# A change to a kernel

A Trainium2 kernel in Tile. Each change is traced through the code before it is run; then its result is given, and at the end why.

## The reference

~~~python
import numpy as np
def setup_inputs():
    batch, m, k, h, n = 16, 512, 768, 3072, 768
    return {
        "x": np.random.randn(batch, m, k).astype(np.float32),
        "w1": np.random.randn(k, h).astype(np.float32),
        "b1": np.random.randn(h).astype(np.float32),
        "w2": np.random.randn(h, n).astype(np.float32),
    }
def reference(x: np.ndarray, w1: np.ndarray, b1: np.ndarray,
              w2: np.ndarray) -> np.ndarray:
    y = np.matmul(x, w1) + b1
    y = np.maximum(y, 0)
    return np.matmul(y, w2).astype(np.float32)
import numpy as _np_drawn
_drawn = setup_inputs
def setup_inputs():
    _np_drawn.random.seed(7499854)
    return _drawn()
~~~

## The kernel

This version passes the check below.

~~~python
from contextlib import ExitStack
import concourse.bass as bass
import concourse.tile as tile
from concourse import bass_utils, mybir
from concourse._compat import with_exitstack
from concourse.masks import make_identity
FP32 = mybir.dt.float32
BF16 = mybir.dt.bfloat16
@with_exitstack
def kernel_body(
    ctx: ExitStack,
    tc: tile.TileContext,
    x: bass.AP,
    w1: bass.AP,
    b1: bass.AP,
    w2: bass.AP,
    out: bass.AP,
):
    nc = tc.nc
    P = 128
    xf = x.flatten_outer_dims()
    of = out.flatten_outer_dims()
    M, K = xf.shape
    K2, H = w1.shape
    H2, N = w2.shape
    assert K2 == K and H2 == H
    KS = K // P
    HS = H // P
    M_BLK = 512
    MSUB = M_BLK // P
    NBLK = M // M_BLK
    NF = 384
    NH = N // NF
    const_pool = ctx.enter_context(tc.tile_pool(name="const", bufs=1))
    w1_sb = const_pool.tile([P, KS, H], BF16)
    w2_sb = const_pool.tile([P, HS, N], BF16)
    b1_sb = const_pool.tile([P, HS], FP32)
    ident = const_pool.tile([P, P], BF16)
    make_identity(nc, ident)
    xload_pool = ctx.enter_context(tc.tile_pool(name="xload", bufs=8))
    xt_pool = ctx.enter_context(tc.tile_pool(name="xt", bufs=3))
    yt_pool = ctx.enter_context(tc.tile_pool(name="yt", bufs=2))
    osb_pool = ctx.enter_context(tc.tile_pool(name="osb", bufs=6))
    tr_psum = ctx.enter_context(tc.tile_pool(name="trps", bufs=2, space=bass.MemoryType.PSUM))
    mm1_psum = ctx.enter_context(tc.tile_pool(name="mm1ps", bufs=2, space=bass.MemoryType.PSUM))
    mm2_psum = ctx.enter_context(tc.tile_pool(name="mm2ps", bufs=4, space=bass.MemoryType.PSUM))
    w1r = w1.rearrange("(ko ki) h -> ki ko h", ki=P)
    def load_xblock(blk):
        m0 = blk * M_BLK
        xls = []
        for ms in range(MSUB):
            xl = xload_pool.tile([P, K], BF16, name="xl")
            nc.gpsimd.dma_start(
                out=xl, in_=xf[m0 + ms * P: m0 + (ms + 1) * P, :])
            xls.append(xl)
        return xls
    def transpose_xblock(xls):
        xt = xt_pool.tile([P, KS, M_BLK], BF16, name="xt")
        for ms in range(MSUB):
            trp = tr_psum.tile([P, KS, P], BF16, name="trp")
            for k in range(KS):
                nc.tensor.transpose(trp[:, k, :],
                                    xls[ms][:, k * P:(k + 1) * P], ident)
            nc.vector.tensor_copy(out=xt[:, :, ms * P:(ms + 1) * P], in_=trp)
        return xt
    def load_w1(ht0, ht1):
        for ht in range(ht0, ht1):
            nc.gpsimd.dma_start(out=w1_sb[:, :, ht * P:(ht + 1) * P],
                                in_=w1r[:, :, ht * P:(ht + 1) * P])
    def load_w2(h0, h1):
        for h in range(h0, h1):
            nc.gpsimd.dma_start(out=w2_sb[:, h, :],
                                in_=w2[h * P:(h + 1) * P, :])
    def mm1(xt):
        yt = yt_pool.tile([P, HS, M_BLK], BF16, name="yt")
        for ht in range(HS):
            ps = mm1_psum.tile([P, M_BLK], FP32, name="mm1p")
            for k in range(KS):
                nc.tensor.matmul(ps,
                                 lhsT=w1_sb[:, k, ht * P:(ht + 1) * P],
                                 rhs=xt[:, k, :],
                                 start=(k == 0), stop=(k == KS - 1))
            nc.scalar.activation(out=yt[:, ht, :], in_=ps,
                                 func=mybir.ActivationFunctionType.Relu,
                                 bias=b1_sb[:, ht:ht + 1])
        return yt
    def mm2(blk, yt):
        m0 = blk * M_BLK
        for ms in range(MSUB):
            osb = osb_pool.tile([P, N], FP32, name="osb")
            pss = [mm2_psum.tile([P, NF], FP32, tag="mm2", name="mm2p")
                   for _ in range(NH)]
            for h in range(HS):
                for j in range(NH):
                    nc.tensor.matmul(pss[j],
                                     lhsT=yt[:, h, ms * P:(ms + 1) * P],
                                     rhs=w2_sb[:, h, j * NF:(j + 1) * NF],
                                     start=(h == 0), stop=(h == HS - 1))
            for j in range(NH):
                nc.vector.tensor_copy(out=osb[:, j * NF:(j + 1) * NF],
                                      in_=pss[j])
            nc.sync.dma_start(out=of[m0 + ms * P: m0 + (ms + 1) * P, :],
                              in_=osb)
    xls0 = load_xblock(0)
    nc.sync.dma_start(out=b1_sb, in_=b1.rearrange("(t p) -> p t", p=P))
    load_w1(0, 6)
    xls1 = load_xblock(1)
    load_w1(6, HS)
    load_w2(0, HS)
    xls_next = [xls0, xls1]
    for blk in range(NBLK):
        xls = xls_next.pop(0)
        xt = transpose_xblock(xls)
        if blk + 2 < NBLK:
            xls_next.append(load_xblock(blk + 2))
        yt = mm1(xt)
        mm2(blk, yt)
_INS = ['x', 'w1', 'b1', 'w2']
_OUTS = [((16, 512, 768), 'float32')]
def kernel(**inputs):
    import numpy as _np
    import concourse.bacc as _bacc
    import concourse.tile as _tile
    from concourse import mybir as _mybir
    from concourse.bass_utils import run_bass_kernel_spmd as _run
    nc = _bacc.Bacc("TRN2", target_bir_lowering=False, num_devices=1)
    arrays, args = {}, []
    for name in _INS:
        a = _np.ascontiguousarray(inputs[name])
        if a.dtype.kind in "iu":
            a = a.astype(_np.int64)
        arrays[f"in_{name}_dram"] = a
        args.append(nc.dram_tensor(f"in_{name}_dram", a.shape, _mybir.dt.from_np(a.dtype), kind="ExternalInput").ap())
    for i, (shape, dtype) in enumerate(_OUTS):
        dt = _mybir.dt.from_np(_np.dtype(dtype))
        args.append(nc.dram_tensor(f"out_{i}_dram", shape, dt, kind="ExternalOutput").ap())
    with _tile.TileContext(nc) as tc:
        kernel_body(tc, *args)
    r = _run(nc, [arrays], core_ids=[0])
    got = tuple(r.results[0][f"out_{i}_dram"] for i in range(len(_OUTS)))
    return got[0]
~~~

## The check

Each version is built for the chip and then run in the instruction-level simulator with its race detector on. The run must end, and the outputs must be finite and agree with the reference within bounds. A version can fail by a data race, a semaphore race, a deadlock, NaN or inf, wrong values, a read of memory that it has not written, or a refusal by the build. The simulator fills memory that was never written with NaN and refuses most reads of bytes that still belong to an earlier tile. Tile gives a tile its slot at its first write; tiles of one tag take their slots in the order in which the code first writes them, while other ready work may be reordered; a deadlock over slots is found when the kernel is built.

## Change 1, to the kernel above

~~~diff
--- before.py
+++ after.py
@@ -5,7 +5,434 @@
 from concourse._compat import with_exitstack
 from concourse.masks import make_identity
 FP32 = mybir.dt.float32
+FP16 = mybir.dt.float16
 BF16 = mybir.dt.bfloat16
+I32 = mybir.dt.int32
+ALU = mybir.AluOpType
+ACTF = mybir.ActivationFunctionType
+AX = mybir.AxisListType
+PSUM = bass.MemoryType.PSUM
+P = 128
+YS = 1.0 / 16.0
+X_HI, W1_HI, W2_HI, B_HI = 10.0, 12.0, 4096.0, 60000.0
+X_LO, W1_LO, W2_LO = 0.125, 0.125, 2.0 ** -6
+def general_path(ctx, tc, xf, w1, b1, w2, of):
+    nc = tc.nc
+    M, K = xf.shape
+    H, N = w2.shape
+    KS, HS, MB = K // P, H // P, 512
+    NF = N // 2
+    const = ctx.enter_context(tc.tile_pool(name="gconst", bufs=1))
+    w1_sb = const.tile([P, KS, H], BF16, name="gw1")
+    w2_sb = const.tile([P, HS, N], BF16, name="gw2")
+    b1_sb = const.tile([P, HS], FP32, name="gb1")
+    ident = const.tile([P, P], BF16, name="gident")
+    make_identity(nc, ident)
+    nc.sync.dma_start(out=b1_sb, in_=b1.rearrange("(t p) -> p t", p=P))
+    nc.gpsimd.dma_start(out=w1_sb, in_=w1.rearrange("(t p) h -> p t h", p=P))
+    nc.gpsimd.dma_start(out=w2_sb, in_=w2.rearrange("(t p) n -> p t n", p=P))
+    xl_pool = ctx.enter_context(tc.tile_pool(name="gxl", bufs=2))
+    xt_pool = ctx.enter_context(tc.tile_pool(name="gxt", bufs=2))
+    yt_pool = ctx.enter_context(tc.tile_pool(name="gyt", bufs=2))
+    o_pool = ctx.enter_context(tc.tile_pool(name="go", bufs=4))
+    ps_t = ctx.enter_context(tc.tile_pool(name="gpt", bufs=2, space=PSUM))
+    ps_1 = ctx.enter_context(tc.tile_pool(name="gp1", bufs=2, space=PSUM))
+    ps_2 = ctx.enter_context(tc.tile_pool(name="gp2", bufs=4, space=PSUM))
+    for m0 in range(0, M, MB):
+        xt = xt_pool.tile([P, KS, MB], BF16, name="gxt")
+        for r in range(0, MB, P):
+            xl = xl_pool.tile([P, K], BF16, name="gxl")
+            nc.gpsimd.dma_start(out=xl, in_=xf[m0 + r:m0 + r + P, :])
+            pt = ps_t.tile([P, KS, P], BF16, name="gpt")
+            for k in range(KS):
+                nc.tensor.transpose(pt[:, k, :], xl[:, k * P:(k + 1) * P], ident)
+            nc.vector.tensor_copy(out=xt[:, :, r:r + P], in_=pt)
+        yt = yt_pool.tile([P, HS, MB], BF16, name="gyt")
+        for h in range(HS):
+            ps = ps_1.tile([P, MB], FP32, name="gp1")
+            for k in range(KS):
+                nc.tensor.matmul(ps, lhsT=w1_sb[:, k, h * P:(h + 1) * P],
+                                 rhs=xt[:, k, :], start=(k == 0), stop=(k == KS - 1))
+            nc.scalar.activation(out=yt[:, h, :], in_=ps, func=ACTF.Relu,
+                                 bias=b1_sb[:, h:h + 1])
+        for r in range(0, MB, P):
+            o = o_pool.tile([P, N], FP32, name="go")
+            for j in range(2):
+                ps = ps_2.tile([P, NF], FP32, name="gp2")
+                for h in range(HS):
+                    nc.tensor.matmul(ps, lhsT=yt[:, h, r:r + P],
+                                     rhs=w2_sb[:, h, j * NF:(j + 1) * NF],
+                                     start=(h == 0), stop=(h == HS - 1))
+                nc.vector.tensor_copy(out=o[:, j * NF:(j + 1) * NF], in_=ps)
+            nc.sync.dma_start(out=of[m0 + r:m0 + r + P, :], in_=o)
+class Strassen:
+    B11, B21, B12, B22, T2, T3, T4 = range(7)
+    T1 = B12
+    A11, A12, A22, A21, S1, S2, S4 = range(7)
+    S3 = A21
+    NCH, TP, MH = 2, 6, 512
+    def __init__(self, ctx, tc, xf, w1, b1, w2, of):
+        self.tc, self.nc = tc, tc.nc
+        self.xf, self.w1, self.b1, self.w2, self.of = xf, w1, b1, w2, of
+        self.M, self.K = xf.shape
+        self.H, self.N = w2.shape
+        self.NH = self.N // 2
+        self.NSB = self.M // (2 * self.MH)
+        self.NIT = self.NCH * self.NSB
+        assert self.K == 6 * P and self.H == self.NCH * 2 * self.TP * P
+        def pool(name, bufs, **kw):
+            return ctx.enter_context(tc.tile_pool(name=name, bufs=bufs, **kw))
+        self.const = pool("const", 1)
+        self.wpool = pool("w", 1)
+        self.xnat_pool = pool("xnat", 2)
+        self.xt_pool = pool("xt", 2)
+        self.xs_pool = pool("xs", 2)
+        self.y_pool = pool("y", self.TP + 3)
+        self.s_pool = pool("s", 2)
+        self.o_pool = pool("o", 2)
+        self.pa = pool("pa", 3, space=PSUM)
+        self.pb = pool("pb", 2, space=PSUM)
+        self.pc = pool("pc", 3, space=PSUM)
+        self.w1s = [None] * self.TP
+        self.w2s = [None] * self.TP
+        self.x = {}
+        self.y = {}
+        self.nstat = 0
+    def constants(self):
+        nc = self.nc
+        HS = self.H // P
+        self.ident = self.const.tile([P, P], FP16, name="ident")
+        make_identity(nc, self.ident)
+        self.b1_sb = self.const.tile([P, HS], FP32, name="b1_sb")
+        nc.sync.dma_start(out=self.b1_sb, in_=self.b1.rearrange("(t p) -> p t", p=P))
+        self.b1y = self.const.tile([P, HS], FP32, name="b1y")
+        nc.vector.tensor_scalar(out=self.b1y, in0=self.b1_sb, scalar1=YS, scalar2=None,
+                                op0=ALU.mult)
+        self.xstat = self.const.tile([P, self.M // P], FP32, name="xstat")
+        self.w1stat = self.const.tile([P, self.NCH * self.TP], FP32, name="w1stat")
+        self.w2stat = self.const.tile([P, self.NCH * self.TP], FP32, name="w2stat")
+    def load_w1(self, c, t):
+        nc = self.nc
+        w = self.wpool.tile([P, 7, 3, P], FP16, name=f"w1s{t}")
+        self.w1s[t] = w
+        w1r = self.w1.rearrange("(k p) h -> p k h", p=P)
+        for half in range(2):
+            h0 = ((2 * c + half) * self.TP + t) * P
+            nc.gpsimd.dma_start(
+                out=w[:, 2 * half:2 * half + 2].rearrange("p a k h -> p (a k) h"),
+                in_=w1r[:, :, h0:h0 + P])
+    def load_w2(self, c, t):
+        nc = self.nc
+        w = self.wpool.tile([P, 7, self.NH], FP16, name=f"w2s{t}")
+        self.w2s[t] = w
+        for half in range(2):
+            h0 = ((2 * c + half) * self.TP + t) * P
+            nc.gpsimd.dma_start(
+                out=w[:, half:half + 3:2, :],
+                in_=self.w2[h0:h0 + P, :].rearrange("p (a n) -> p a n", a=2))
+    def sums_w(self, w):
+        nc = self.nc
+        for o, i, j in ((self.T3, self.B22, self.B12), (self.T1, self.B12, self.B11),
+                        (self.T2, self.B22, self.T1), (self.T4, self.B21, self.T2)):
+            nc.vector.tensor_tensor(out=w[:, o], in0=w[:, i], in1=w[:, j],
+                                    op=ALU.subtract)
+    def stat_w(self, stat, c, t, w):
+        free = "p a k h -> p (a k h)" if len(w.shape) == 4 else "p a n -> p (a n)"
+        i = c * self.TP + t
+        self.nc.vector.tensor_reduce(out=stat[:, i:i + 1], in_=w[:, 0:4].rearrange(free),
+                                     axis=AX.X, op=ALU.max, apply_absolute_value=True)
+    def load_x(self, it):
+        nc = self.nc
+        m0 = (it % self.NSB) * 2 * self.MH
+        self.xnat = []
+        for half in range(2):
+            xn = self.xnat_pool.tile([P, 4, self.K], FP16, name="xn")
+            r = self.xf[m0 + half * self.MH:m0 + (half + 1) * self.MH, :]
+            nc.gpsimd.dma_start(out=xn, in_=r.rearrange("(s p) k -> p s k", p=P))
+            self.xnat.append(xn)
+    def alloc_x(self, it):
+        xt = self.xt_pool.tile([P, 6, 2 * self.MH], FP16, name="xt")
+        xs = self.xs_pool.tile([P, 4, 3, self.MH], FP16, name="xs")
+        self.x[it] = (xt, xs)
+    def transpose_x_dma(self, it, half):
+        xt, _ = self.x[it]
+        for s in range(4):
+            c0 = half * self.MH + s * P
+            self.nc.sync.dma_start_transpose(out=xt[:, :, c0:c0 + P],
+                                             in_=self.xnat[half][:, s, :])
+    def transpose_x_pe(self, it):
+        nc = self.nc
+        xt, _ = self.x[it]
+        for half in range(2):
+            for s in range(4):
+                pt = self.pa.tile([P, 6, P], FP16, name="a")
+                for k in range(6):
+                    nc.tensor.transpose(pt[:, k, :],
+                                        self.xnat[half][:, s, k * P:(k + 1) * P], self.ident)
+                c0 = half * self.MH + s * P
+                if s % 2:
+                    nc.scalar.copy(out=xt[:, :, c0:c0 + P], in_=pt)
+                else:
+                    nc.vector.tensor_copy(out=xt[:, :, c0:c0 + P], in_=pt)
+    def stat_x(self, it, half, s):
+        i = (it * 2 + half) * 4 + s
+        self.nc.vector.tensor_reduce(out=self.xstat[:, i:i + 1],
+                                     in_=self.xnat[half][:, s, :], axis=AX.X, op=ALU.max,
+                                     apply_absolute_value=True)
+    def sums_x(self, it, which):
+        nc = self.nc
+        xt, xs = self.x[it]
+        a11, a12 = xt[:, 0:3, 0:self.MH], xt[:, 3:6, 0:self.MH]
+        a21, a22 = xt[:, 0:3, self.MH:], xt[:, 3:6, self.MH:]
+        o, i, j, op = (
+            (xs[:, 0], a21, a22, ALU.add),
+            (xs[:, 1], xs[:, 0], a11, ALU.subtract),
+            (xs[:, 2], a11, a21, ALU.subtract),
+            (xs[:, 3], a12, xs[:, 1], ALU.subtract))[which]
+        nc.vector.tensor_tensor(out=o, in0=i, in1=j, op=op)
+    def first(self, it, t):
+        nc = self.nc
+        c = it // self.NSB
+        xt, xs = self.x[it]
+        w = self.w1s[t]
+        MH = self.MH
+        g = {}
+        h1, h2 = (2 * c * self.TP + t), ((2 * c + 1) * self.TP + t)
+        bias1, bias2 = self.b1y[:, h1:h1 + 1], self.b1y[:, h2:h2 + 1]
+        y = self.y_pool.tile([P, 7, MH], FP16, name="y")
+        self.y[it, t] = y
+        def mm(ps, rhs, slot, start):
+            for k in range(3):
+                nc.tensor.matmul(ps, lhsT=w[:, slot, k, :], rhs=rhs[:, k, :],
+                                 start=(start and k == 0), stop=(k == 2),
+                                 skip_group_check=True)
+        def p1():
+            g["a"] = self.pa.tile([P, MH], FP32, name="a")
+            mm(g["a"], xt[:, 0:3, 0:MH], self.B11, True)
+            g["s1"] = self.s_pool.tile([P, MH], FP32, name="s1", bufs=1)
+            nc.scalar.activation(out=g["s1"], in_=g["a"], func=ACTF.Identity,
+                                 bias=bias1, scale=YS)
+        def p2():
+            g["b"] = self.pb.tile([P, MH], FP32, name="b")
+            mm(g["b"], xt[:, 3:6, 0:MH], self.B21, True)
+            nc.vector.scalar_tensor_tensor(out=y[:, self.A11], in0=g["b"], scalar=YS,
+                                           in1=g["s1"], op0=ALU.mult, op1=ALU.add)
+        def p6():
+            mm(g["a"], xs[:, 1], self.T2, False)
+            g["s2"] = self.s_pool.tile([P, MH], FP32, name="s2")
+            nc.scalar.activation(out=g["s2"], in_=g["a"], func=ACTF.Identity,
+                                 bias=bias2, scale=YS)
+        def p5():
+            g["c"] = self.pc.tile([P, MH], FP32, name="c")
+            mm(g["c"], xs[:, 0], self.T1, True)
+            g["s5"] = self.s_pool.tile([P, MH], FP32, name="s5", bufs=1)
+            nc.scalar.activation(out=g["s5"], in_=g["c"], func=ACTF.Identity,
+                                 bias=bias2, scale=YS)
+        def p7():
+            mm(g["a"], xs[:, 2], self.T3, False)
+            nc.vector.scalar_tensor_tensor(out=y[:, self.A22], in0=g["a"], scalar=YS,
+                                           in1=g["s5"], op0=ALU.mult, op1=ALU.add)
+        def p3():
+            mm(g["c"], xs[:, 3], self.B22, False)
+            nc.vector.scalar_tensor_tensor(out=y[:, self.A12], in0=g["c"], scalar=YS,
+                                           in1=g["s2"], op0=ALU.mult, op1=ALU.add)
+            nc.vector.tensor_scalar(out=y[:, 0:3], in0=y[:, 0:3], scalar1=0.0,
+                                    scalar2=None, op0=ALU.max)
+        def p4():
+            mm(g["a"], xt[:, 3:6, MH:], self.T4, False)
+            nc.scalar.activation(out=y[:, self.A21], in_=g["a"], func=ACTF.Relu,
+                                 bias=bias1, scale=YS)
+            tt = nc.vector.tensor_tensor
+            tt(out=y[:, self.S1], in0=y[:, self.A21], in1=y[:, self.A22], op=ALU.add)
+            tt(out=y[:, self.S3], in0=y[:, self.A11], in1=y[:, self.A21], op=ALU.subtract)
+            tt(out=y[:, self.S2], in0=y[:, self.S1], in1=y[:, self.A11], op=ALU.subtract)
+            tt(out=y[:, self.S4], in0=y[:, self.A12], in1=y[:, self.S2], op=ALU.subtract)
+        return [p1, p2, p6, p5, p7, p3, p4]
+    def second(self, it, j):
+        nc = self.nc
+        c, sb = divmod(it, self.NSB)
+        NH = self.NH
+        ys = [self.y[it, t] for t in range(self.TP)]
+        ws = list(self.w2s)
+        g = {}
+        inv = 1.0 / YS
+        def mm(ps, op, slot, start):
+            for t in range(self.TP):
+                nc.tensor.matmul(ps, lhsT=ys[t][:, op, j * P:(j + 1) * P],
+                                 rhs=ws[t][:, slot, :], start=(start and t == 0),
+                                 stop=(t == self.TP - 1), skip_group_check=True)
+        def copy(name, ps):
+            g[name] = self.s_pool.tile([P, self.MH], FP32, name=name,
+                                       bufs=2 if name == "s2" else 1)
+            nc.scalar.activation(out=g[name][:, 0:NH], in_=ps, func=ACTF.Copy, scale=inv)
+        def add(o, ps, s):
+            nc.vector.scalar_tensor_tensor(out=o, in0=ps, scalar=inv, in1=g[s][:, 0:NH],
+                                           op0=ALU.mult, op1=ALU.add)
+        def store(o, half):
+            r = sb * 2 * self.MH + half * self.MH + j * P
+            if c == 0:
+                nc.sync.dma_start(out=self.of[r:r + P, :], in_=o)
+            else:
+                nc.gpsimd.dma_start(out=self.of[r:r + P, :], in_=o, accum_op=ALU.add)
+        def p1():
+            g["a"] = self.pa.tile([P, self.MH], FP32, name="a")[:, 0:NH]
+            mm(g["a"], self.A11, self.B11, True)
+            copy("s1", g["a"])
+        def p2():
+            g["b"] = self.pb.tile([P, self.MH], FP32, name="b")[:, 0:NH]
+            mm(g["b"], self.A12, self.B21, True)
+            g["o1"] = self.o_pool.tile([P, self.N], FP32, name="o1")
+            add(g["o1"][:, 0:NH], g["b"], "s1")
+        def p6():
+            mm(g["a"], self.S2, self.T2, False)
+            copy("s2", g["a"])
+        def p5():
+            g["c"] = self.pc.tile([P, self.MH], FP32, name="c")[:, 0:NH]
+            mm(g["c"], self.S1, self.T1, True)
+            copy("s5", g["c"])
+        def p7():
+            mm(g["a"], self.S3, self.T3, False)
+            g["o2"] = self.o_pool.tile([P, self.N], FP32, name="o2")
+            add(g["o2"][:, NH:], g["a"], "s5")
+        def p3():
+            mm(g["c"], self.S4, self.B22, False)
+            add(g["o1"][:, NH:], g["c"], "s2")
+            store(g["o1"], 0)
+        def p4():
+            mm(g["a"], self.A22, self.T4, False)
+            nc.scalar.activation(out=g["o2"][:, 0:NH], in_=g["a"], func=ACTF.Copy,
+                                 scale=inv)
+            store(g["o2"], 1)
+        return [p1, p2, p6, p5, p7, p3, p4]
+    def out_of_range(self):
+        nc = self.nc
+        viol = self.const.tile([P, 7], FP32, name="viol")
+        ext = self.const.tile([P, 7], FP32, name="ext")
+        col = 0
+        for stat, hi, lo in ((self.xstat, X_HI, X_LO), (self.w1stat, W1_HI, W1_LO),
+                             (self.w2stat, W2_HI, W2_LO)):
+            for op, lim, cmp in ((ALU.max, hi, ALU.is_gt), (ALU.min, lo, ALU.is_lt)):
+                e = ext[:, col:col + 1]
+                nc.vector.tensor_reduce(out=e, in_=stat, axis=AX.X, op=op)
+                nc.vector.tensor_scalar(out=viol[:, col:col + 1], in0=e, scalar1=lim,
+                                        scalar2=None, op0=cmp)
+                col += 1
+        e = ext[:, col:col + 1]
+        nc.vector.tensor_reduce(out=e, in_=self.b1_sb, axis=AX.X, op=ALU.max,
+                                apply_absolute_value=True)
+        nc.vector.tensor_scalar(out=viol[:, col:col + 1], in0=e, scalar1=B_HI,
+                                scalar2=None, op0=ALU.is_gt)
+        ones = self.const.tile([P, 1], FP16, name="ones")
+        nc.vector.memset(ones, 1.0)
+        v16 = self.const.tile([P, 7], FP16, name="v16")
+        nc.vector.tensor_copy(out=v16, in_=viol)
+        ps = self.pb.tile([P, self.MH], FP32, name="b")
+        nc.tensor.matmul(ps[0:1, 0:7], lhsT=ones, rhs=v16, start=True, stop=True)
+        tot = self.const.tile([1, 1], FP32, name="tot")
+        nc.vector.tensor_reduce(out=tot, in_=ps[0:1, 0:7], axis=AX.X, op=ALU.add)
+        flag = self.const.tile([1, 1], I32, name="flag")
+        nc.vector.tensor_copy(out=flag, in_=tot)
+        return nc.values_load(flag[0:1, 0:1], min_val=0, max_val=7 * P,
+                              skip_runtime_bounds_check_because="a count of at most 7 * 128")
+    def run(self):
+        TP, NSB, NIT = self.TP, self.NSB, self.NIT
+        self.constants()
+        self.load_w1(0, 0)
+        self.load_x(0)
+        for t in range(1, TP):
+            self.load_w1(0, t)
+        self.alloc_x(0)
+        self.transpose_x_pe(0)
+        self.sums_w(self.w1s[0])
+        for i in range(4):
+            self.sums_x(0, i)
+        for half in range(2):
+            for s in range(4):
+                self.stat_x(0, half, s)
+        self.load_x(1)
+        for t in range(TP):
+            self.load_w2(0, t)
+        groups = []
+        def m1(it, t):
+            groups.append(("m1", it, t))
+        for t in range(TP):
+            m1(0, t)
+        for it in range(NIT):
+            if it + 1 < NIT:
+                m1(it + 1, 0)
+                m1(it + 1, 1)
+            for j in range(4):
+                groups.append(("m2", it, j))
+            if it + 1 < NIT:
+                for t in range(2, TP):
+                    m1(it + 1, t)
+        order = sorted((7 * n + 2 * i, n, i) for n in range(len(groups)) for i in range(7))
+        steps = {}
+        self.bad = None
+        for _, n, i in order:
+            kind, it, q = groups[n]
+            if i == 0:
+                self.before(kind, it, q)
+                steps[n] = (self.first if kind == "m1" else self.second)(it, q)
+            steps[n][i]()
+            self.after(kind, it, q, i)
+            if i == 6:
+                del steps[n]
+    def before(self, kind, it, q):
+        if kind == "m1" and it == 0 and q >= 1:
+            self.sums_w(self.w1s[q])
+        if kind == "m1" and it == self.NSB and q in (0, 1):
+            pass
+    def after(self, kind, it, q, i):
+        TP, NSB, NIT = self.TP, self.NSB, self.NIT
+        if kind == "m1" and it >= 1 and q == 0 and i == 0 and it + 1 < NIT:
+            self.load_x(it + 1)
+        if kind == "m2" and it + 2 < NIT:
+            if q == 0 and i == 1:
+                self.alloc_x(it + 2)
+                self.transpose_x_dma(it + 2, 0)
+            if q == 0 and i == 4:
+                self.transpose_x_dma(it + 2, 1)
+            if q in (1, 2) and it + 2 < NSB and i in (0, 2, 3, 5):
+                self.stat_x(it + 2, q - 1, (0, 2, 3, 5).index(i))
+            if q == 2 and i in (1, 4):
+                self.sums_x(it + 2, i // 4)
+            if q == 3 and i in (1, 4):
+                self.sums_x(it + 2, 2 + i // 4)
+        if kind == "m1" and it == 0:
+            if q == 1 and i == 0:
+                self.alloc_x(1)
+                self.transpose_x_dma(1, 0)
+                self.transpose_x_dma(1, 1)
+            if q == 3 and i in (1, 2, 4, 6):
+                self.stat_x(1, 0, (1, 2, 4, 6).index(i))
+            if q == 4 and i in (1, 2, 4, 6):
+                self.stat_x(1, 1, (1, 2, 4, 6).index(i))
+            if q == 5 and i in (0, 2, 4, 6):
+                self.sums_x(1, i // 2)
+        if kind == "m1" and it == 1 and q in (0, 1) and i in (1, 3, 5):
+            self.sums_w(self.w2s[3 * q + i // 2])
+        if kind == "m2" and it in (1, NSB + 1) and i in (1, 4):
+            k = q * 2 + i // 4
+            if k < TP:
+                self.stat_w(self.w1stat, it // NSB, k, self.w1s[k])
+        if kind == "m2" and it in (2, NSB + 2) and i in (1, 4):
+            k = q * 2 + i // 4
+            if k < TP:
+                self.stat_w(self.w2stat, it // NSB, k, self.w2s[k])
+        if kind == "m1" and it == NSB - 1 and i == 6:
+            self.load_w1(1, q)
+        if kind == "m2" and it == NSB - 2 and q == 3 and i in (2, 5):
+            self.sums_w(self.w1s[i // 3])
+        if kind == "m2" and it == NSB - 1 and i == 3:
+            self.sums_w(self.w1s[2 + q])
+        if kind == "m2" and it == NSB - 1 and q == 3 and i == 6:
+            for t in range(TP):
+                self.load_w2(1, t)
+        if kind == "m1" and it == NSB + 1 and q in (0, 1) and i in (1, 3, 5):
+            self.sums_w(self.w2s[3 * q + i // 2])
+        if kind == "m2" and it == NSB + 3 and q == 3 and i == 6:
+            self.bad = self.out_of_range()
 @with_exitstack
 def kernel_body(
     ctx: ExitStack,
@@ -16,105 +443,15 @@
     w2: bass.AP,
     out: bass.AP,
 ):
-    nc = tc.nc
-    P = 128
     xf = x.flatten_outer_dims()
     of = out.flatten_outer_dims()
-    M, K = xf.shape
-    K2, H = w1.shape
-    H2, N = w2.shape
-    assert K2 == K and H2 == H
-    KS = K // P
-    HS = H // P
-    M_BLK = 512
-    MSUB = M_BLK // P
-    NBLK = M // M_BLK
-    NF = 384
-    NH = N // NF
-    const_pool = ctx.enter_context(tc.tile_pool(name="const", bufs=1))
-    w1_sb = const_pool.tile([P, KS, H], BF16)
-    w2_sb = const_pool.tile([P, HS, N], BF16)
-    b1_sb = const_pool.tile([P, HS], FP32)
-    ident = const_pool.tile([P, P], BF16)
-    make_identity(nc, ident)
-    xload_pool = ctx.enter_context(tc.tile_pool(name="xload", bufs=8))
-    xt_pool = ctx.enter_context(tc.tile_pool(name="xt", bufs=3))
-    yt_pool = ctx.enter_context(tc.tile_pool(name="yt", bufs=2))
-    osb_pool = ctx.enter_context(tc.tile_pool(name="osb", bufs=6))
-    tr_psum = ctx.enter_context(tc.tile_pool(name="trps", bufs=2, space=bass.MemoryType.PSUM))
-    mm1_psum = ctx.enter_context(tc.tile_pool(name="mm1ps", bufs=2, space=bass.MemoryType.PSUM))
-    mm2_psum = ctx.enter_context(tc.tile_pool(name="mm2ps", bufs=4, space=bass.MemoryType.PSUM))
-    w1r = w1.rearrange("(ko ki) h -> ki ko h", ki=P)
-    def load_xblock(blk):
-        m0 = blk * M_BLK
-        xls = []
-        for ms in range(MSUB):
-            xl = xload_pool.tile([P, K], BF16, name="xl")
-            nc.gpsimd.dma_start(
-                out=xl, in_=xf[m0 + ms * P: m0 + (ms + 1) * P, :])
-            xls.append(xl)
-        return xls
-    def transpose_xblock(xls):
-        xt = xt_pool.tile([P, KS, M_BLK], BF16, name="xt")
-        for ms in range(MSUB):
-            trp = tr_psum.tile([P, KS, P], BF16, name="trp")
-            for k in range(KS):
-                nc.tensor.transpose(trp[:, k, :],
-                                    xls[ms][:, k * P:(k + 1) * P], ident)
-            nc.vector.tensor_copy(out=xt[:, :, ms * P:(ms + 1) * P], in_=trp)
-        return xt
-    def load_w1(ht0, ht1):
-        for ht in range(ht0, ht1):
-            nc.gpsimd.dma_start(out=w1_sb[:, :, ht * P:(ht + 1) * P],
-                                in_=w1r[:, :, ht * P:(ht + 1) * P])
-    def load_w2(h0, h1):
-        for h in range(h0, h1):
-            nc.gpsimd.dma_start(out=w2_sb[:, h, :],
-                                in_=w2[h * P:(h + 1) * P, :])
-    def mm1(xt):
-        yt = yt_pool.tile([P, HS, M_BLK], BF16, name="yt")
-        for ht in range(HS):
-            ps = mm1_psum.tile([P, M_BLK], FP32, name="mm1p")
-            for k in range(KS):
-                nc.tensor.matmul(ps,
-                                 lhsT=w1_sb[:, k, ht * P:(ht + 1) * P],
-                                 rhs=xt[:, k, :],
-                                 start=(k == 0), stop=(k == KS - 1))
-            nc.scalar.activation(out=yt[:, ht, :], in_=ps,
-                                 func=mybir.ActivationFunctionType.Relu,
-                                 bias=b1_sb[:, ht:ht + 1])
-        return yt
-    def mm2(blk, yt):
-        m0 = blk * M_BLK
-        for ms in range(MSUB):
-            osb = osb_pool.tile([P, N], FP32, name="osb")
-            pss = [mm2_psum.tile([P, NF], FP32, tag="mm2", name="mm2p")
-                   for _ in range(NH)]
-            for h in range(HS):
-                for j in range(NH):
-                    nc.tensor.matmul(pss[j],
-                                     lhsT=yt[:, h, ms * P:(ms + 1) * P],
-                                     rhs=w2_sb[:, h, j * NF:(j + 1) * NF],
-                                     start=(h == 0), stop=(h == HS - 1))
-            for j in range(NH):
-                nc.vector.tensor_copy(out=osb[:, j * NF:(j + 1) * NF],
-                                      in_=pss[j])
-            nc.sync.dma_start(out=of[m0 + ms * P: m0 + (ms + 1) * P, :],
-                              in_=osb)
-    xls0 = load_xblock(0)
-    nc.sync.dma_start(out=b1_sb, in_=b1.rearrange("(t p) -> p t", p=P))
-    load_w1(0, 6)
-    xls1 = load_xblock(1)
-    load_w1(6, HS)
-    load_w2(0, HS)
-    xls_next = [xls0, xls1]
-    for blk in range(NBLK):
-        xls = xls_next.pop(0)
-        xt = transpose_xblock(xls)
-        if blk + 2 < NBLK:
-            xls_next.append(load_xblock(blk + 2))
-        yt = mm1(xt)
-        mm2(blk, yt)
+    with ExitStack() as main:
+        s = Strassen(main, tc, xf, w1, b1, w2, of)
+        with tc.manual_schedule():
+            s.run()
+    with tc.If(s.bad > 0, preferred_fallthrough_block=False):
+        with ExitStack() as general:
+            general_path(general, tc, xf, w1, b1, w2, of)
 _INS = ['x', 'w1', 'b1', 'w2']
 _OUTS = [((16, 512, 768), 'float32')]
 def kernel(**inputs):
~~~

### Trace

1. The hunks in order.
 - Globals: FP16, I32, `YS = 1/16`, range limits.
 - `general_path`: the earlier algorithm with new pools, used as a fallback.
 - `Strassen.__init__`: pools const, w, xnat, xt, xs, y (`TP + 3` = 9), s, o; PSUM pa 3, pb 2, pc 3.
 - Loads, sums, statistics, transposes of x.
 - `first`: seven products into the y tile's slots 0..6.
 - `second`: seven products from six y tiles into o1 and o2; chunk 0 stores, chunk 1 accumulates.
 - `out_of_range`: a flag loaded into registers.
 - `run`, `before`, `after`: group list, skewed step order, side work.
 - `kernel_body`: `manual_schedule` around `run`, then a `tc.If` fallback.

2. Space, since it looks tight. w: 12 tags × 5376 = 64512. y: 9 × 7168 = 64512. xnat 2 × 6144 = 12288. xt 24576, xs 24576. s: s1 2048 + s2 4096 + s5 2048 = 8192. o: 2 tags × 2 × 3072 = 12288. Sum 210944. Constants: 256 + 96 + 96 + 256 + 48 + 48 + 28 + 28 + 2 + 14 + 4 + 4 = 880, or 1024 if each is rounded to 32 bytes. Total 211968 against 208 KiB = 212992 (the Trainium skill, SBUF, gives about 208 KiB usable). It fits. PSUM is 3 + 2 + 3 = 8 banks; the transpose tile `[P, 6, P]` FP16 is 1536 bytes, one bank. The fallback's pools open after `main` closes.

3. Weight layout. `w[:, half:half+3:2]` puts row half 0 in slots 0, 2 (B11, B12) and half 1 in 1, 3 (B21, B22). For w1, column half 0 fills slots 0, 1 with the two k halves. `T1 = B12` is overwritten in place, but T3 reads B12 first and no product reads it later. T4 = B21 − T2 makes `p4` an addition. Closes.

4. Products in `first`. Bank a holds P1, then P1+P6, then +P7, then +P4; bank c holds P5, then P5+P3. A11 = P1+P2+bias1, A22 = a + s5, A12 = c + s2, A21 = a + bias1: the Winograd form, with each bias on its column half. Since `start=True` comes only on the first matmul of each bank, later ones add, as the Trainium skill's PSUM page describes. The in-place S3 over A21 comes after S1 has read A21. The algebra closes.
 What matters later: A11 is written raw in `p2` (i=1); A12 in `p3` (i=5); ReLU on slots 0..2 also in `p3`; S1, S2, S3, S4 in `p4` (i=6).

5. Step order. Key of step i of group n is `7 * n + 2 * i`, so a group spans 7n to 7n+12 and overlaps its successor, which starts at 7n+7. PSUM: a lives 7n..7n+12, at most two live of 3. c lives 7n+6..7n+10. s2 is written at 7n+4 and read last at 7n+10, the next write at 7n+11. s1 and s5 end before their next write. No slot cycle there.

6. x buffers. `load_x(1)` comes after every transpose and statistic of `xnat` for 0. `load_x(2)` is at m1(1,0), n=6, key 42; the last stat of x(1) is at m1(0,4) i=6, key 40. `sums_x(1, ·)` at m1(0,5) have keys 35, 39, 43, 47; m1(1,0) reads S2 at 46, S1 at 48, S3 at 50, S4 at 52. Each is traced before its read. xt(2) is allocated at m2(0,0) i=1, key 58, after m1(0,5) ends at 47. Closes.

7. Weights' second chunk. `load_w1(1,q)` is at m1(7,q) i=6, after that group's last read. Sums for t=0, 1 are at m2(6,3), and t=2..5 at m2(7,q) i=3, each before m1(8,t). w2: sums at m1(1,0) and m1(1,1); t=5 has n=7, i=5, key 59; m2(0,0) first needs T2 at n=8, i=2, key 60. Closes by one key. `load_w2(1,t)` follows m2(7,3) i=6.

8. y tiles across m1 and m2. First trip: groups 0..5 are m1(0,0..5), 6 and 7 are m1(1,0), m1(1,1), 8..11 are m2(0,0..3). m1(0,5) ends at 35+12 = 47; m2(0,0) starts at 56. The two inserted groups keep them apart. Slots: 8 live during m2(0), and m1(1,2) adds the ninth; m1(1,3) first writes after m2(0,3) ends. 9 suffice. A middle trip, it=7, inserts m1(8,0), m1(8,1) likewise.

9. Last trip: are two groups still inserted? At it=14 the list receives m1(15,0), m1(15,1), m2(14,0..3), m1(15,2..5). At it=15, `if it + 1 < NIT` is 16 < 16, false, so m2(15,0) directly follows m1(15,5). Counting: 6 + 15 × 10 = 156 groups before it, so m1(15,5) is n=155 and m2(15,0) is n=156.
 Keys of m1(15,5): p1 1085, p2 1087, p6 1089, p5 1091, p7 1093, p3 1095, p4 1097. Keys of m2(15,0): p1 1092, p2 1094, p6 1096, p5 1098.
 - m2 `p1` at 1092 reads `y[15,5]` A11: written at 1087, but its ReLU is at 1095. Raw values.
 - m2 `p2` at 1094 does `mm(g["b"], self.A12, self.B21, True)` with t=5 included by `for t in range(self.TP)`. A12 of `y[15,5]` is written by `p3` at 1095, one step later.
 - m2 `p6` at 1096 reads S2, written in `p4` at 1097.

10. Could scheduling restore the order? Dependencies are taken from traced accesses: a read traced before the write becomes a write-after-read, so p3's write waits for the matmul. The block also sits under `tc.manual_schedule()`. Nothing moves the write ahead. `y[15,5]` is tile 96 of 9 slots, so its A12 bytes still hold an earlier y tile's data; this tile has claimed the slot by its A11 and A22 writes only. The matmul reads bytes its tile never wrote.

11. Remaining places. Flag: w1stat is complete at m2(9), w2stat at m2(10), xstat at m2(5); `out_of_range` runs at m2(11,3). randn stays within the limits, so the fallback is not taken. Chunk 1 stores with `accum_op` from GpSimd, the engine the Trainium skill's DMA page requires for accumulate, onto rows stored eight iterations earlier; their ordering rests on tracked DRAM dependencies, which the printed lines do not show. fp16 with `YS` keeps y well inside range. Transposing DMAs are all issued from the sync queue, one stream, with 2-byte data.

12. Weighing. The certain fault is the missing spacing at the last iteration: m2(15,0) `p2` reads A12 of `y[15,5]` before it is written, on every schedule. The raw A11 read one step earlier would only give wrong values, met at the final comparison; the unwritten read stops the run first. Forecast: a read of memory the tile has not written, holding an earlier tile's data.

Verdict before the run: it reads memory that it has not written, or goes out of bounds (chance of passing: 4 in 100).

### Result

The version read memory that it had not written, or went out of bounds.

~~~text
RuntimeError: Attempt to read data for sbuf tensor y_8058 (id: 786) accessed memory that's potentially conflicting with
  - y_7454 (line 202, id: 729)
~~~

## Trying a fix

Step 9 found it. `y_8058` (id 786) is likely `y[15,5]`; `y_7454` (id 729) is likely `y[14,2]`, nine y tiles and 57 SBUF tiles earlier, counted without PSUM. A repair must start m2(15,0), now at 1092, after 1097, moving the last four groups together.

~~~diff
--- before.py
+++ after.py
@@ -367,5 +367,7 @@
                 for t in range(2, TP):
                     m1(it + 1, t)
-        order = sorted((7 * n + 2 * i, n, i) for n in range(len(groups)) for i in range(7))
+        last = len(groups) - 4
+        order = sorted((7 * (n + (n >= last)) + 2 * i, n, i)
+                       for n in range(len(groups)) for i in range(7))
         steps = {}
         self.bad = None
~~~

The last four groups, m2(15,0..3), move by 7 keys, so m2(15,0) starts at 1099, after m1(15,5) ends at 1097; A11 is then also read after its ReLU. No tile is added, and every earlier key stands. The remaining risk is a fault hidden until the end: the accumulating stores, the flag with its `tc.If`, or fp16 accuracy. The sums and ranges recounted hold, so a pass is likely. Chance of passing: 85 in 100.

The patched version passed the check.

The run confirms that the new order ends the refused read and that the outputs agree; the patched version was not run on a chip. The patch cures the order, giving up the interleaving of `m1(15,5)` with `m2(15,0)`. "must start m2(15,0), now at 1092, after 1097" is too strict: at 1096 A11 and A12 are rectified, and `p6` would read S2 at 1100. The tile names were marked likely.

## Why change 1 failed

The deciding rule, stated in the check, is that most reads of bytes still belonging to an earlier tile are refused, and this matmul's read of A12 was. A tile's first write gives it the whole slot, but A12's bytes stay the earlier tile's until `p3` writes them.

Before the change nothing could read early: `mm1` wrote every `ht` of `yt` before `mm2` was traced.

A chip would be harmed too: the printed order multiplies stale A12 data and A11 before its ReLU, so the results would be wrong (not run).

The trace in hindsight. Step 9 decided it: the missing inserted groups at it=15 and the A12 read at 1094 before its write at 1095. Those keys recount correctly, as does the SBUF sum of 211968 bytes. Step 10 leaned on an assumption about `tc.manual_schedule()` and dependency tracking; the message agrees with its conclusion that the read stays ahead of the write. The second fault named, the raw A11 read at 1092, is gone from the patched version, where that read falls at 1099. The accumulate-store ordering, which step 11 rested on unprinted DRAM tracking, was not settled by the failing run; the patched version keeps those stores and passed the check.

To carry over. When a software pipeline spaces producer and consumer by inserting the next iteration's groups, compute the issue keys for the last iteration, where those groups vanish, and compare each consumer read with the producer's last write of that same slice, in-place updates such as the ReLU included.
